# A change to a kernel

A Trainium2 kernel in Tile. Each change is traced through the code before it is run; then its result is given, and at the end why.

## The inputs

From the reference program:

~~~python
D_MODEL = 1024
BATCH = 1
SEQ = 512
DEPTH = 1
D_MIX = D_MODEL
ATTN_HEAD_DIM = 64
ATTN_HEADS = (D_MIX // 2) // ATTN_HEAD_DIM
ATTN_KV_HEADS = 2
ATTN_WIDTH = ATTN_HEADS * ATTN_HEAD_DIM
ATTN_KV_WIDTH = ATTN_KV_HEADS * ATTN_HEAD_DIM
WINDOW = 128
BLOCK = 128
ROPE_THETA = 10000.0
GLA_HEADS = 4
GLA_WIDTH = D_MIX - ATTN_WIDTH
GLA_DV = GLA_WIDTH // GLA_HEADS
GLA_DK = GLA_DV // 2
GLA_QK_WIDTH = GLA_HEADS * GLA_DK
GLA_GATE_RANK = 16
GLA_GATE_TAU = 16.0
GLA_CHUNK = 64
D_FF = 2816
PLE_DIM = 256
EPS = 1e-6
IN_SIZES = (ATTN_WIDTH, ATTN_KV_WIDTH, ATTN_KV_WIDTH,
            GLA_QK_WIDTH, GLA_QK_WIDTH, GLA_WIDTH, GLA_GATE_RANK, GLA_WIDTH)
D_IN = sum(IN_SIZES)
kernel_name = "hymba_swa_sink_gla_macaron_ple"
_drawn_inputs = setup_inputs
def setup_inputs(seed: int = 0) -> dict:
    key = jax.random.key(seed)
    ks = jax.random.split(key, 24)
    L, D, F = DEPTH, D_MODEL, D_FF
    def w(k, shape, fan_in):
        return jax.random.normal(k, shape, jnp.float32) * (fan_in ** -0.5)
    def gain(k, shape):
        return 1.0 + 0.05 * jax.random.normal(k, shape, jnp.float32)
    return {
        "x": jax.random.normal(ks[0], (BATCH, SEQ, D), jnp.float32),
        "p": jax.random.normal(ks[1], (L, BATCH, SEQ, PLE_DIM), jnp.float32),
        "ffn1_norm": gain(ks[2], (L, D)),
        "ffn1_w_gate": w(ks[3], (L, D, F), D),
        "ffn1_w_up": w(ks[4], (L, D, F), D),
        "ffn1_w_down": w(ks[5], (L, F, D), F),
        "mix_norm": gain(ks[6], (L, D)),
        "w_in": w(ks[7], (L, D, D_IN), D),
        "q_norm": gain(ks[8], (L, ATTN_HEAD_DIM)),
        "k_norm": gain(ks[9], (L, ATTN_HEAD_DIM)),
        "attn_sinks": 0.5 * jax.random.normal(ks[10], (L, ATTN_HEADS), jnp.float32),
        "gla_w_gate_up": w(ks[11], (L, GLA_GATE_RANK, GLA_QK_WIDTH), GLA_GATE_RANK),
        "gla_b_gate": 0.1 * jax.random.normal(ks[12], (L, GLA_QK_WIDTH), jnp.float32),
        "gla_out_norm": gain(ks[13], (L, GLA_DV)),
        "w_out": w(ks[14], (L, D_MIX, D), D_MIX),
        "ffn2_norm": gain(ks[15], (L, D)),
        "ffn2_w_gate": w(ks[16], (L, D, F), D),
        "ffn2_w_up": w(ks[17], (L, D, F), D),
        "ffn2_w_down": w(ks[18], (L, F, D), F),
        "ple_gate_norm": gain(ks[19], (L, D)),
        "ple_w_gate": w(ks[20], (L, D, D), D),
        "ple_w_proj": w(ks[21], (L, PLE_DIM, D), PLE_DIM),
        "ple_norm": gain(ks[22], (L, D)),
    }
def setup_inputs(seed=0):
    import zlib
    import numpy as np
    out = dict(_drawn_inputs(seed))
    spreads = {}
    factors = {'q_norm': 8.0,
     'k_norm': 8.0,
     'attn_sinks': 187.463,
     'gla_b_gate': 3.75,
     'gla_out_norm': 3.096,
     'ffn2_norm': 3.39,
     'ple_gate_norm': 20.548,
     'ple_norm': 8.035}
    for name, (base, spread) in spreads.items():
        noise = np.random.default_rng([zlib.crc32(name.encode()), seed]).standard_normal(out[name].shape)
        drawn = base * np.exp(spread * noise) if base else spread * noise
        out[name] = __import__('jax').numpy.asarray(drawn.astype(out[name].dtype))
    for name, factor in factors.items():
        out[name] = (out[name] * factor).astype(out[name].dtype)
    return out
~~~

## The kernel

This version passes the check below.

~~~python
from contextlib import ExitStack
import numpy as np
import concourse.bass as bass
from concourse import mybir
from concourse.masks import make_identity
F32 = mybir.dt.float32
F32R = mybir.dt.float32r
I32 = mybir.dt.int32
AF = mybir.ActivationFunctionType
ALU = mybir.AluOpType
AX = mybir.AxisListType
P = 128
S = 512
NT = S // P
D = 1024
KC = D // P
F = 2816
NF = F // P
EPS = 1e-6
NEG = -3.0e38
LEVELS = (64, 32, 16, 8, 4, 2, 1)
GROUPS = ((0, 8), (8, 16), (16, 22))
class Weights:
    def __init__(self, nc, rawp, ringp, ahead):
        self.nc, self.rawp, self.ringp, self.ahead = nc, rawp, ringp, ahead
        self.units, self.where, self.tiles = [], {}, {}
        self.done = self.loaded = 0
        self.raws = []
    def add(self, keys, shape, loads, views, after=None):
        for k in keys:
            self.where[k] = len(self.units)
        self.units.append((keys, shape, loads, views))
    def add_cols(self, name, w, c0, nf):
        keys = [(name, c0 // P + i) for i in range(nf)]
        src = w[:, c0:c0 + nf * P].rearrange("(k p) c -> p k c", p=P)
        self.add(keys, [P, KC, nf * P], [(slice(0, P), src)], [
            (lambda r, i=i: r[:, :, i * P:(i + 1) * P]) for i in range(nf)])
    def add_rows(self, name, w, k0, nk, c0, n, tag=None):
        src = w[k0 * P:(k0 + nk) * P, c0:c0 + n].rearrange("(k p) c -> p k c", p=P)
        keys = [(name, c0 if tag is None else tag, k0 + i) for i in range(0, nk, 2)]
        self.add(keys, [P, nk, n], [(slice(0, P), src)], [
            (lambda r, i=i: r[:, i:i + 2, :]) for i in range(0, nk, 2)])
    def load(self):
        nc = self.nc
        keys, shape, loads, views = self.units[self.loaded]
        n = shape[1] * shape[2]
        u = self.loaded
        self.loaded += 1
        raw_t = self.rawp.tile([P, 2048], F32, name=f"wraw{u}", tag="wraw")
        raw = raw_t[:, :n].rearrange("p (k c) -> p k c", k=shape[1])
        for sl, src in loads:
            d = raw
            if isinstance(sl, tuple):
                d, sl = raw[:, :, sl[1]], sl[0]
            nc.sync.dma_start(out=d[sl], in_=src)
        self.raws.append(raw)
    def split(self):
        nc = self.nc
        u = self.done
        while self.loaded <= u:
            self.load()
        keys, shape, loads, views = self.units[u]
        raw = self.raws[u]
        self.done += 1
        for i, (k, view) in enumerate(zip(keys, views)):
            v = view(raw)
            a, b = v.shape[1], v.shape[2]
            hi_t = self.ringp.tile([P, 1024], F32R, name=f"whi{u}_{i}", tag="whi")
            lo_t = self.ringp.tile([P, 1024], F32R, name=f"wlo{u}_{i}", tag="wlo")
            hi = hi_t[:, :a * b].rearrange("p (a b) -> p a b", a=a)
            lo = lo_t[:, :a * b].rearrange("p (a b) -> p a b", a=a)
            nc.scalar.copy(hi, v)
            nc.vector.tensor_sub(lo, v, hi.bitcast(F32))
            self.tiles[k] = (hi, lo)
    def get(self, key, ahead=None):
        want = min(self.where[key] + 1 + (self.ahead if ahead is None else ahead), len(self.units))
        while self.done < want:
            self.split()
        return self.tiles[key]
def hymba_kernel(tc, A, out):
    nc = tc.nc
    ctx = ExitStack()
    pool = lambda name, bufs=1, **kw: ctx.enter_context(tc.tile_pool(name=name, bufs=bufs, **kw))
    cst = pool("cst")
    xp = pool("xp")
    rawp = pool("rawp", 2)
    ringp = pool("ringp", 5)
    smp = pool("smp", 4)
    w4p = pool("w4p", 4)
    psp = pool("psp", 1, space=bass.MemoryType.PSUM)
    drp = pool("drp", 1, space=bass.MemoryType.DRAM)
    def psA(name):
        return psp.tile([P, 512], F32, name=name, tag="psA", bufs=2)
    def psT(name):
        return psp.tile([P, 512], F32, name=name, tag="psT", bufs=4)
    def psG(name):
        return psp.tile([P, 512], F32, name=name, tag="psG", bufs=2)
    def w4(name):
        return w4p.tile([P, 1024], F32, name=name, tag="w4")
    def small(name, n):
        return smp.tile([P, 16], F32, name=name, tag="sm", bufs=16)[:, :n]
    def mm(o, l, r, start, stop_, **kw):
        nc.tensor.matmul(o, lhsT=l, rhs=r, start=start, stop=stop_, **kw)
    def mm3(o, l, r, start, stop_):
        mm(o, l[0], r[0], start, False)
        mm(o, l[0], r[1], False, False)
        mm(o, l[1], r[0], False, stop_)
    idn = cst.tile([P, P], F32, name="idn")
    make_identity(nc, idn)
    nhalf = cst.tile([P, 16], F32, name="nhalf")
    nc.gpsimd.memset(nhalf, -0.5)
    def gain_tile(name):
        t = w4(f"gain_{name}")
        nc.gpsimd.dma_start(out=t, in_=A[name].partition_broadcast(P))
        return t
    hpool = ExitStack()
    hp = hpool.enter_context(tc.tile_pool(name="hp1", bufs=1, reuse_waits="tile"))
    h = [hp.tile([P, D], F32, name=f"h{t}") for t in range(NT)]
    W = Weights(nc, rawp, ringp, 4)
    def add_ffn(i):
        g, u, d = A[f"ffn{i}_w_gate"], A[f"ffn{i}_w_up"], A[f"ffn{i}_w_down"]
        for f0, f1 in GROUPS:
            for f in range(f0, f1, 2):
                W.add_cols(f"g{i}", g, f * P, 2)
                W.add_cols(f"u{i}", u, f * P, 2)
            for c0 in (0, 512):
                for f in range(f0, f1, 4):
                    W.add_rows(f"d{i}", d, f, min(4, f1 - f), c0, 512)
    W.add_rows("ple", A["ple_w_proj"], 0, 2, 0, 512)
    W.add_rows("ple", A["ple_w_proj"], 0, 2, 512, 512)
    add_ffn(1)
    win = A["w_in"]
    for k0 in (0, 4):
        ab = win[k0 * P:(k0 + 4) * P, :].rearrange("(k p) c -> p k c", p=P)
        W.add([("kvr", 0, k0), ("kvr", 0, k0 + 2)], [P, 4, 272],
              [((slice(0, P), slice(0, 256)), ab[:, :, 512:768]),
               ((slice(0, P), slice(256, 272)), ab[:, :, 1792:1808])],
              [lambda r: r[:, 0:2, :], lambda r: r[:, 2:4, :]])
    for k0 in (0, 4):
        W.add_rows("aq", win, k0, 4, 0, 512)
    W.add_cols("in", win, 768, 2)
    W.add_cols("in", win, 1024, 2)
    for k0 in (0, 4):
        W.add_rows("gv", win, k0, 4, 1280, 512)
    for k0 in (0, 4):
        W.add_rows("gog", win, k0, 4, 1808, 512)
    for c0 in (0, 512):
        wo = A["w_out"][:, c0:c0 + 512]
        W.add([("wo", c0, 0), ("wo", c0, 2)], [P, 4, 512],
              [(slice(g * 64, g * 64 + 64), wo[g * 256:(g + 1) * 256, :].rearrange("(k d) c -> d k c", d=64))
               for g in range(2)],
              [lambda r: r[:, 0:2, :], lambda r: r[:, 2:4, :]])
        W.add_rows("wo", A["w_out"], 4, 4, c0, 512)
    add_ffn(2)
    for c0 in (0, 512):
        for k0 in (0, 4):
            W.add_rows("pg", A["ple_w_gate"], k0, 4, c0, 512)
    def split_psum(hi, lo, ps):
        nc.scalar.copy(hi, ps)
        nc.vector.tensor_sub(lo, ps, hi.bitcast(F32))
    def rms_scale(ms, n, name):
        rs = small(f"rs_{name}", n)
        nc.gpsimd.tensor_tensor(rs, ms, nhalf[:, :n], op=ALU.pow)
        return rs
    def norm(t, gain, nT, name):
        nrm = w4(f"nrm_{name}{t}")
        ss = small(f"ss_{name}{t}", 2)
        for c in range(2):
            sl = slice(c * 512, c * 512 + 512)
            nc.scalar.activation(nrm[:, sl], h[t][:, sl], AF.Square, scale=1.0 / 32.0, accum_out=ss[:, c:c + 1])
        ms = small(f"ms_{name}{t}", 1)
        nc.vector.scalar_tensor_tensor(ms, ss[:, 0:1], EPS, ss[:, 1:2], ALU.add, ALU.add)
        rs = rms_scale(ms, 1, f"{name}{t}")
        nc.vector.scalar_tensor_tensor(nrm, h[t], rs, gain, ALU.mult, ALU.mult)
        for b in range(2):
            ps = psT(f"ntr_{name}{t}_{b}")
            for k in range(4):
                nc.tensor.transpose(ps[:, k * P:(k + 1) * P], nrm[:, (4 * b + k) * P:(4 * b + k + 1) * P], idn)
            psv = ps.rearrange("p (k c) -> p k c", k=4)
            dst = [x[:, 4 * b:4 * b + 4, t * P:(t + 1) * P] for x in nT]
            split_psum(dst[0], dst[1], psv)
    def norm_pair(p, name):
        return (p.tile([P, KC, S], F32R, name=f"nhi_{name}", tag="nhi"),
                p.tile([P, KC, S], F32R, name=f"nlo_{name}", tag="nlo"))
    def tokens(t):
        return slice(t * P, (t + 1) * P)
    def gemm_ts(ps, xT, t, tiles):
        n = len(tiles)
        for j, (wh, wl) in enumerate(tiles):
            for i in range(2):
                k = 2 * j + i
                mm3(ps, (xT[0][:, k, tokens(t)], xT[1][:, k, tokens(t)]), (wh[:, i, :], wl[:, i, :]),
                    k == 0, k == 2 * n - 1)
    def ffn(i, nT, p, done):
        first = True
        for f0, f1 in GROUPS:
            acts = {}
            for fa in range(f0, f1, 2):
                fs = (fa, fa + 1)
                wts = [(W.get((f"g{i}", f)), W.get((f"u{i}", f))) for f in fs]
                pss = [(psT(f"pg{i}_{f}"), psT(f"pu{i}_{f}")) for f in fs]
                halves = ((0, 256), (256, 512)) if first else ((0, 512),)
                first = False
                for a, b in halves:
                    for j in range(2):
                        for m in range(2):
                            wh, wl = wts[j][m]
                            for k in range(KC):
                                mm3(pss[j][m][:, a:b], (wh[:, k, :], wl[:, k, :]),
                                    (nT[0][:, k, a:b], nT[1][:, k, a:b]), k == 0, k == KC - 1)
                for j, f in enumerate(fs):
                    pg, pu = pss[j]
                    sg = p.tile([P, S], F32, name=f"sg{i}_{f}", tag="sg", bufs=2)
                    nc.scalar.activation(sg, pg, AF.Silu)
                    af = p.tile([P, S], F32, name=f"af{i}_{f}", tag="af", bufs=2)
                    nc.vector.tensor_mul(af, pu, sg)
                    ahi = p.tile([P, S], F32R, name=f"ahi{i}_{f}", tag="ahi", bufs=8)
                    alo = p.tile([P, S], F32R, name=f"alo{i}_{f}", tag="alo", bufs=8)
                    nc.scalar.copy(ahi, af)
                    nc.vector.tensor_sub(alo, af, ahi.bitcast(F32))
                    acts[f] = (ahi, alo)
            for c0 in (0, 512):
                tiles = [W.get((f"d{i}", c0, f)) for f in range(f0, f1, 2)]
                for t in range(NT):
                    ps = psA(f"pd{i}_{f0}_{c0}_{t}")
                    for j, (wh, wl) in enumerate(tiles):
                        for q in range(2):
                            f = f0 + 2 * j + q
                            ah, al = acts[f]
                            mm3(ps, (ah[:, tokens(t)], al[:, tokens(t)]), (wh[:, q, :], wl[:, q, :]),
                                f == f0, f == f1 - 1)
                    hs = h[t][:, c0:c0 + 512]
                    nc.vector.scalar_tensor_tensor(hs, ps, 0.5, hs, ALU.mult, ALU.add)
                    if c0 and f1 == NF:
                        done(t)
    emb_d = [drp.tile([P, D], F32, name=f"emb_d{t}") for t in range(NT)]
    nT1 = norm_pair(xp, "f1")
    with tc.tile_pool(name="plep", bufs=1, reuse_waits="tile") as plep:
        praw = plep.tile([P, NT, 256], F32, name="praw")
        nc.sync.dma_start(out=praw, in_=A["p"].rearrange("(t p) c -> p t c", p=P))
        W.load()
        nc.sync.dma_start(out=h[0], in_=A["x"][0:P, :])
        W.load()
        for t in range(1, NT):
            nc.sync.dma_start(out=h[t], in_=A["x"][t * P:(t + 1) * P, :])
        g1 = gain_tile("ffn1_norm")
        pT = (plep.tile([P, 2, S], F32R, name="pThi"), plep.tile([P, 2, S], F32R, name="pTlo"))
        for k in range(2):
            ps = psA(f"ptr{k}")
            for t in range(NT):
                nc.tensor.transpose(ps[:, tokens(t)], praw[:, t, k * P:(k + 1) * P], idn)
            split_psum(pT[0][:, k, :], pT[1][:, k, :], ps)
        wpe = [W.get(("ple", c0, 0), 0) for c0 in (0, 512)]
        for t in range(NT):
            norm(t, g1, nT1, "f1")
        eo = [plep.tile([P, D], F32, name=f"eo{t}") for t in range(NT)]
        sse = small("sse", 8)
        for c in range(2):
            sl = slice(c * 512, c * 512 + 512)
            for t in range(NT):
                ps = (psT, psA)[t % 2](f"pe{c}_{t}")
                gemm_ts(ps, pT, t, [wpe[c]])
                nc.scalar.activation(eo[t][:, sl], ps, AF.Square, scale=1.0 / 32.0,
                                     accum_out=sse[:, 2 * t + c:2 * t + c + 1])
                nc.vector.tensor_copy(eo[t][:, sl], ps)
        W.get(("u1", 0), 0)
        ple_g = gain_tile("ple_norm")
        sse = sse.rearrange("p (t c) -> p t c", c=2)
        ms = small("mse", 4)
        nc.vector.scalar_tensor_tensor(ms, sse[:, :, 0], EPS, sse[:, :, 1], ALU.add, ALU.add)
        rs = rms_scale(ms, 4, "e")
        for t in range(NT):
            nc.vector.scalar_tensor_tensor(eo[t], eo[t], rs[:, t:t + 1], ple_g, ALU.mult, ALU.mult)
            nc.gpsimd.dma_start(out=emb_d[t], in_=eo[t])
    def cload(name, shape, dtype=F32, src=None, dst=None):
        t = cst.tile(shape, dtype, name=f"c_{name}")
        nc.gpsimd.dma_start(out=t, in_=A[name] if src is None else src)
        return t
    amask = cload("amask", [P, 256])
    lmask = cload("lmask", [P, 7, 64], I32)
    tri = cload("tri", [P, P])
    wup = cst.tile([17, 256], F32, name="wup")
    nc.gpsimd.dma_start(out=wup[0:16, :], in_=A["gla_w_gate_up"])
    nc.gpsimd.dma_start(out=wup[16:17, :], in_=A["gla_b_gate"])
    sink = cload("attn_sinks", [P, 8], src=A["attn_sinks"].partition_broadcast(P))
    gdv = cload("gla_out_norm", [P, 128], src=A["gla_out_norm"].partition_broadcast(P))
    nsink = cst.tile([P, 8], F32, name="nsink")
    nc.vector.tensor_scalar_mul(nsink, sink, -1.0)
    gqk = cst.tile([P, 2, 64], F32, name="gqk")
    nc.gpsimd.dma_start(out=gqk[:, 0, :], in_=A["q_norm"].partition_broadcast(P))
    nc.gpsimd.dma_start(out=gqk[:, 1, :], in_=A["k_norm"].partition_broadcast(P))
    nc.vector.tensor_scalar_mul(gqk[:, 1, :], gqk[:, 1, :], 8.0)
    rtab = []
    for w in range(2):
        cs = cst.tile([P, NT, 64], F32, name=f"rc{w}")
        sn = cst.tile([P, NT, 64], F32, name=f"rsn{w}")
        nc.gpsimd.dma_start(out=cs, in_=A["rcos"].rearrange("(t p) c -> p t c", p=P))
        nc.gpsimd.dma_start(out=sn, in_=A["rsin"].rearrange("(t p) c -> p t c", p=P))
        gb = gqk[:, w, :]
        nc.vector.tensor_mul(cs, cs, gb.unsqueeze(1).broadcast_to([P, NT, 64]))
        for a, b in ((0, 32), (32, 0)):
            nc.vector.tensor_mul(sn[:, :, a:a + 32], sn[:, :, a:a + 32],
                                 gb[:, b:b + 32].unsqueeze(1).broadcast_to([P, NT, 32]))
        rtab.append((cs, sn))
    with tc.tile_pool(name="ffn1p", bufs=1, reuse_waits="tile") as fp:
        gm = gain_tile("mix_norm")
        nTm = norm_pair(xp, "mix")
        h_d = [drp.tile([P, D], F32, name=f"h_d{t}") for t in range(NT)]
        def after1(t):
            norm(t, gm, nTm, "mx")
            nc.sync.dma_start(out=h_d[t], in_=h[t])
        ffn(1, nT1, fp, after1)
    hpool.close()
    mx = tc.tile_pool(name="mixp", bufs=1, reuse_waits="tile")
    mp = mx.__enter__()
    araw = mp.tile([P, 4, S], F32, name="araw")
    gv = [mp.tile([P, 512], F32, name=f"gv{t}") for t in range(NT)]
    def t2(name):
        return mp.tile([P, 512], F32, name=name, tag="t2", bufs=6)
    def heads(x):
        return x.rearrange("p (a d) -> p a d", d=64)
    def head_scale(src, name):
        sq = t2(f"sq_{name}")
        nc.scalar.activation(sq, src, AF.Square)
        ss = small(f"qs_{name}", 8)
        nc.vector.reduce_sum(ss, heads(sq), AX.X)
        nc.vector.tensor_scalar_add(ss, ss, 64.0 * EPS)
        return rms_scale(ss, 8, f"q_{name}")
    def rotate(x, tab, wide, name):
        t1 = t2(f"r1_{name}")
        tt = t2(f"r2_{name}")
        cs, sn = tab
        nc.vector.tensor_mul(wide(t1, 0, 64), wide(x, 0, 64), cs(0, 64))
        nc.vector.tensor_mul(wide(tt, 0, 32), wide(x, 32, 32), sn(0, 32))
        nc.vector.tensor_mul(wide(tt, 32, 32), wide(x, 0, 32), sn(32, 32))
        nc.vector.tensor_add(t1, t1, tt)
        return t1
    kall = t2("kall")
    vr = mp.tile([P, NT, 144], F32, name="vr")
    tiles = [W.get(("kvr", 0, k)) for k in (0, 2, 4, 6)]
    for t in range(NT):
        ps = psA(f"kvr{t}")
        gemm_ts(ps[:, :272], nTm, t, tiles)
        nc.vector.tensor_copy(kall[:, tokens(t)], ps[:, 0:128])
        nc.scalar.copy(vr[:, t, :], ps[:, 128:272])
    rs = head_scale(kall, "k")
    kn = t2("kn")
    nc.vector.tensor_mul(heads(kn), heads(kall), rs.unsqueeze(2).broadcast_to([P, 8, 64]))
    kr = rotate(kn, [lambda a, n, x=x: x[:, :, a:a + n].unsqueeze(2).broadcast_to([P, NT, 2, n]) for x in rtab[1]],
                lambda x, a, n: x.rearrange("p (t h d) -> p t h d", t=NT, h=2)[:, :, :, a:a + n], "k")
    kT = mp.tile([P, S], F32, name="kT")
    ps = psT("ktr")
    for t in range(NT):
        nc.tensor.transpose(ps[:, tokens(t)], kr[:, tokens(t)], idn)
    nc.scalar.copy(kT, ps)
    glT = t2("glT")[0:17, :]
    nc.gpsimd.memset(glT, 1.0)
    ps = psG("gltr")
    for t in range(NT):
        nc.tensor.transpose(ps[0:16, tokens(t)], vr[:, t, 128:144], idn)
    nc.scalar.copy(glT[0:16, :], ps[0:16, :])
    la = w4("la")
    lb = w4("lb")
    for a in range(2):
        ps = psG(f"gx{a}")
        for b in range(2):
            mm(ps[:, b * 256:(b + 1) * 256], glT[:, tokens(2 * a + b)], wup, True, True)
        sl = slice(a * 512, a * 512 + 512)
        nc.scalar.activation(lb[:, sl], ps, AF.Abs)
        nc.scalar.activation(lb[:, sl], lb[:, sl], AF.Exp, scale=-1.0)
        nc.scalar.activation(lb[:, sl], lb[:, sl], AF.Ln, bias=1.0)
        nc.vector.scalar_tensor_tensor(la[:, sl], ps, 0.0, lb[:, sl], ALU.min, ALU.subtract)
    bT = mp.tile([P, 2, S], F32, name="bT")
    for a in range(2):
        ps = psG(f"cum{a}")
        for t in range(NT):
            mm(ps[:, tokens(t)], la[:, t * 256 + a * P:t * 256 + (a + 1) * P], tri, True, True)
        nc.scalar.copy(bT[:, a, :], ps)
    qTs = {}
    aq_tiles = [W.get(("aq", 0, k)) for k in (0, 2, 4, 6)]
    def queries(n):
        ps = psA(f"aq{n}")
        gemm_ts(ps, nTm, n, aq_tiles)
        rs = head_scale(ps, f"q{n}")
        qn = t2(f"qn{n}")
        qv = qn.rearrange("p (h g d) -> p g h d", h=4, g=2)
        src = ps.rearrange("p (g h d) -> p g h d", h=4, g=2)
        rb = rs.unsqueeze(2).broadcast_to([P, 8, 64])
        for g in range(2):
            nc.vector.tensor_mul(qv[:, g], src[:, g], rb[:, 4 * g:4 * g + 4, :])
        qr = rotate(qn, [lambda a, m, x=x: x[:, n, a:a + m].unsqueeze(1).broadcast_to([P, 8, m]) for x in rtab[0]],
                    lambda x, a, m: heads(x)[:, :, a:a + m], f"q{n}")
        ps = psT(f"qtr{n}")
        for k in range(4):
            nc.tensor.transpose(ps[:, tokens(k)], qr[:, tokens(k)], idn)
        qT = mp.tile([P, 512], F32, name=f"qT{n}", tag="qT", bufs=4)
        nc.scalar.copy(qT, ps)
        qTs[n] = qT.rearrange("p (a c) -> p a c", a=4)
    es_ = {}
    def scores(u):
        n, g = divmod(u, 2)
        gs = slice(g * 64, g * 64 + 64)
        k0 = (n - 1) * P if n else 0
        nk = 256 if n else 128
        e = mp.tile([P, 4, 256], F32, name=f"e{n}_{g}", tag="e", bufs=3)
        mxt = small(f"mx{n}_{g}", 4)
        den = small(f"den{n}_{g}", 4)
        for a in range(2):
            sc = psT(f"sc{n}_{g}_{a}").rearrange("p (a c) -> p a c", a=2)
            for b in range(2):
                mm(sc[:, b, :nk], qTs[n][gs, 2 * a + b, :], kT[gs, k0:k0 + nk], True, True)
            nc.vector.tensor_add(e[:, 2 * a:2 * a + 2, :nk], sc[:, :, :nk],
                                 amask[:, 256 - nk:].unsqueeze(1).broadcast_to([P, 2, nk]))
        nc.vector.reduce_max(mxt, e[:, :, :nk], AX.X)
        negm = small(f"nm{n}_{g}", 4)
        nc.vector.scalar_tensor_tensor(negm, mxt, -1.0, nsink[:, 4 * g:4 * g + 4], ALU.mult, ALU.min)
        es = small(f"es{n}_{g}", 4)
        nc.vector.tensor_add(es, negm, sink[:, 4 * g:4 * g + 4])
        nc.scalar.activation(es, es, AF.Exp)
        for a in range(4):
            nc.scalar.activation(e[:, a, :nk], e[:, a, :nk], AF.Exp, bias=negm[:, a:a + 1],
                                 accum_out=den[:, a:a + 1])
        nc.vector.tensor_add(den, den, es)
        rden = small(f"rd{n}_{g}", 4)
        nc.vector.reciprocal(rden, den)
        nc.vector.tensor_mul(e[:, :, :nk], e[:, :, :nk], rden.unsqueeze(2).broadcast_to([P, 4, nk]))
        es_[u] = e
    def weighted(u):
        n, g = divmod(u, 2)
        gs = slice(g * 64, g * 64 + 64)
        e = es_.pop(u)
        kbs = (0, 1) if n else (0,)
        pbs = []
        for kb in kbs:
            pt = psT(f"pt{n}_{g}_{kb}")
            for a in range(4):
                nc.tensor.transpose(pt[:, tokens(a)], e[:, a, kb * P:(kb + 1) * P], idn)
            pb = mp.tile([P, 512], F32, name=f"pb{n}_{g}_{kb}", tag="pb", bufs=4)
            (nc.scalar.copy if kb == 0 else nc.vector.tensor_copy)(pb, pt)
            pbs.append(pb)
        pv = psT(f"pv{n}_{g}")
        for kb in kbs:
            mm(pv[gs, :], vr[:, n - len(kbs) + 1 + kb, g * 64:g * 64 + 64], pbs[kb], kb == 0, kb == kbs[-1])
        nc.scalar.copy(araw[gs, :, tokens(n)], pv[gs].rearrange("p (a c) -> p a c", a=4))
    gqT = mp.tile([P, 2, S], F32, name="gqT")
    gkT = mp.tile([P, 2, S], F32, name="gkT")
    bF, qF, kF = (x.rearrange("p a s -> p (a s)") for x in (bT, gqT, gkT))
    def gla_qk(j):
        wh, wl = W.get(("in", 6 + j))
        ps = psA(f"gqk{j}")
        for k in range(KC):
            mm3(ps, (wh[:, k, :], wl[:, k, :]), (nTm[0][:, k, :], nTm[1][:, k, :]), k == 0, k == KC - 1)
        if j < 2:
            nc.scalar.activation(gqT[:, j, :], ps, AF.Copy, bias=0.0, scale=0.125)
        else:
            nc.scalar.copy(gkT[:, j - 2, :], ps)
    gv_tiles, gog_tiles, gog = [], [], []
    def gla_v(t):
        if not gv_tiles:
            gv_tiles.extend(W.get(("gv", 1280, k)) for k in (0, 2, 4, 6))
        ps = psA(f"gv_{t}")
        gemm_ts(ps, nTm, t, gv_tiles)
        nc.scalar.copy(gv[t], ps)
    def gla_gate(t):
        if not gog_tiles:
            gog_tiles.extend(W.get(("gog", 1808, k)) for k in (0, 2, 4, 6))
        ps = psA(f"gog_{t}")
        gemm_ts(ps, nTm, t, gog_tiles)
        g = mp.tile([P, 512], F32, name=f"gog{t}", tag="qT", bufs=4)
        nc.scalar.copy(g, ps)
        gog.append(g)
    Ac = [mp.tile([P, 8, 64], F32, name=f"Ac{p}") for p in range(2)]
    At = [w4(f"At{p}").rearrange("p (n c) -> p n c", c=P) for p in range(2)]
    def gla_clear():
        for p in range(2):
            nc.gpsimd.memset(Ac[p], 0.0)
            nc.gpsimd.memset(At[p][64:128, :, 0:64], 0.0)
    def gla_level(li):
        s = LEVELS[li]
        X = w4(f"X{s}")
        Xv, bv, kv, qv = (x.rearrange("p (n c) -> p n c", c=2 * s) for x in (X, bF, kF, qF))
        ref = bv[:, :, s - 1:s].broadcast_to([P, 512 // s, s])
        lo, hi = slice(0, s), slice(s, 2 * s)
        nc.vector.tensor_sub(Xv[:, :, lo], ref, bv[:, :, lo])
        nc.vector.tensor_sub(Xv[:, :, hi], bv[:, :, hi], ref)
        nc.scalar.activation(X, X, AF.Exp)
        nc.vector.tensor_mul(Xv[:, :, lo], Xv[:, :, lo], kv[:, :, lo])
        nc.vector.tensor_mul(Xv[:, :, hi], Xv[:, :, hi], qv[:, :, hi])
        for p in range(2):
            pr = slice(p * 64, p * 64 + 64)
            psv = psG(f"gr{s}_{p}").rearrange("p (n c) -> p n c", c=64)
            for n in range(8):
                if s == 64:
                    mm(psv[0:64, n, :], X[pr, n * P:n * P + 64], X[pr, n * P + 64:n * P + P], True, True)
                else:
                    for j in range(2):
                        x = X[pr, n * P + j * 64:n * P + j * 64 + 64]
                        mm(psv[j * 64:j * 64 + 64, n, :], x, x, True, True)
            if s == 64:
                nc.scalar.copy(At[p][0:64, :, 64:128], psv[0:64])
            else:
                nc.vector.copy_predicated(Ac[p], lmask[:, li - 1, :].unsqueeze(1).broadcast_to([P, 8, 64]), psv)
    def gla_diagonal():
        for p in range(2):
            pr = slice(p * 64, p * 64 + 64)
            psv = psG(f"gd_{p}").rearrange("p (n c) -> p n c", c=64)
            for n in range(8):
                for j in range(2):
                    sl = slice(n * P + j * 64, n * P + j * 64 + 64)
                    mm(psv[j * 64:j * 64 + 64, n, :], kF[pr, sl], qF[pr, sl], True, True)
            nc.vector.copy_predicated(Ac[p], lmask[:, 6, :].unsqueeze(1).broadcast_to([P, 8, 64]), psv)
    def gla_scores_out():
        for p in range(2):
            nc.scalar.copy(At[p][0:64, :, 0:64], Ac[p][0:64])
            nc.scalar.copy(At[p][64:128, :, 64:128], Ac[p][64:128])
    qb = mp.tile([P, 2, S], F32, name="qb")
    ebl = mp.tile([P, 8], F32, name="ebl")
    kdT = mp.tile([P, 3, 2, P], F32, name="kdT")
    St = [None] * NT
    def gla_decay():
        qbF = qb.rearrange("p a s -> p (a s)")
        bC = bF.rearrange("p (n c) -> p n c", c=P)
        nc.scalar.activation(qbF, bF, AF.Exp)
        nc.vector.tensor_copy(ebl, qbF.rearrange("p (n c) -> p n c", c=P)[:, :, P - 1])
        nc.vector.tensor_mul(qbF, qbF, qF)
        kd = w4("kd")
        kdC = kd.rearrange("p (n c) -> p n c", c=P)
        nc.vector.tensor_sub(kdC, bC[:, :, P - 1:P].broadcast_to([P, 8, P]), bC)
        nc.scalar.activation(kd, kd, AF.Exp)
        nc.vector.tensor_mul(kd, kd, kF)
        for c in range(3):
            ps = psG(f"kdt{c}")
            for a in range(2):
                nc.tensor.transpose(ps[:, a * P:(a + 1) * P], kdC[:, a * 4 + c, :], idn)
            nc.scalar.copy(kdT[:, c], ps[:, :256].rearrange("p (a c) -> p a c", a=2))
    def gla_state(c):
        dS = psG(f"dS{c}").rearrange("p (a c) -> p a c", c=P)
        for p in range(2):
            for a in range(2):
                hd = 2 * a + p
                mm(dS[p * 64:p * 64 + 64, a, :], kdT[:, c, a, p * 64:p * 64 + 64],
                   gv[c][:, hd * P:(hd + 1) * P], True, True)
        Sn = mp.tile([P, 2, P], F32, name=f"S{c}", tag="S", bufs=3)
        for a in range(2):
            if c == 0:
                nc.vector.tensor_copy(Sn[:, a, :], dS[:, a, :])
            else:
                nc.vector.scalar_tensor_tensor(Sn[:, a, :], St[c][:, a, :], ebl[:, a * 4 + c:a * 4 + c + 1],
                                               dS[:, a, :], ALU.mult, ALU.add)
        St[c + 1] = Sn
    ons = {}
    def gla_out(c):
        ops = [psT(f"o{c}_{p}").rearrange("p (a c) -> p a c", c=P) for p in range(2)]
        sq = t2(f"osq{c}")
        sqv = sq.rearrange("p (q a c) -> p q a c", q=2, a=2)
        for p in range(2):
            pr = slice(p * 64, p * 64 + 64)
            for a in range(2):
                hd = 2 * a + p
                mm(ops[p][:, a, :], At[p][:, a * 4 + c, :], gv[c][:, hd * P:(hd + 1) * P], True, c == 0)
                if c:
                    mm(ops[p][:, a, :], qb[pr, a, tokens(c)], St[c][pr, a, :], False, True)
            nc.scalar.activation(sqv[:, p], ops[p][:, 0:2, :], AF.Square)
        ss = small(f"oss{c}", 4)
        nc.vector.reduce_sum(ss, sq.rearrange("p (a c) -> p a c", c=P), AX.X)
        nc.vector.tensor_scalar(ss, ss, 1.0 / 128.0, EPS, ALU.mult, ALU.add)
        rs = rms_scale(ss, 4, f"o{c}")
        on = t2(f"on{c}")
        onv = on.rearrange("p (a q c) -> p q a c", q=2, a=2)
        for p in range(2):
            nc.vector.tensor_mul(onv[:, p], ops[p][:, 0:2, :],
                                 rs[:, 2 * p:2 * p + 2].unsqueeze(2).broadcast_to([P, 2, P]))
        ons[c] = on
    def gla_silu(c):
        g = gog[c]
        g4 = g.rearrange("p (a c) -> p a c", c=P)
        nc.scalar.activation(g, g, AF.Silu)
        nc.vector.tensor_mul(g4, g4, gdv.unsqueeze(1).broadcast_to([P, 4, P]))
    def gla_mix(c, mixT):
        on = ons[c]
        nc.vector.tensor_mul(on, on, gog[c])
        ps = psG(f"otr{c}")
        for k in range(4):
            nc.tensor.transpose(ps[:, tokens(k)], on[:, tokens(k)], idn)
        split_psum(mixT[0][:, 4:8, tokens(c)], mixT[1][:, 4:8, tokens(c)], ps.rearrange("p (k c) -> p k c", k=4))
    gla_clear()
    queries(0)
    queries(1)
    scores(0)
    queries(2)
    scores(1), weighted(0)
    scores(2), weighted(1)
    queries(3)
    scores(3), weighted(2)
    gla_qk(0)
    scores(4), weighted(3)
    gla_qk(1)
    scores(5), weighted(4)
    gla_qk(2)
    gla_qk(3)
    gla_decay()
    scores(6), weighted(5)
    gla_v(0)
    gla_level(0)
    scores(7), weighted(6)
    gla_v(1)
    gla_level(1)
    weighted(7)
    gla_v(2)
    gla_level(2)
    gla_v(3)
    gla_level(3)
    for c in range(3):
        gla_state(c)
    gla_gate(0)
    gla_level(4)
    gla_gate(1)
    gla_level(5)
    gla_gate(2)
    gla_level(6)
    gla_diagonal()
    gla_scores_out()
    gla_gate(3)
    mixT = norm_pair(xp, "mo")
    for c in range(NT):
        gla_silu(c)
    for t in range(NT):
        nc.scalar.copy(mixT[0][:, 0:4, tokens(t)], araw[:, :, tokens(t)])
        nc.vector.tensor_sub(mixT[1][:, 0:4, tokens(t)], araw[:, :, tokens(t)],
                             mixT[0][:, 0:4, tokens(t)].bitcast(F32))
    gla_out(0)
    gla_out(1)
    gla_mix(0, mixT)
    gla_out(2)
    gla_mix(1, mixT)
    gla_out(3)
    gla_mix(2, mixT)
    gla_mix(3, mixT)
    mx.__exit__(None, None, None)
    hp = hpool.enter_context(tc.tile_pool(name="hp2", bufs=1, reuse_waits="tile"))
    h = [hp.tile([P, D], F32, name=f"h2_{t}") for t in range(NT)]
    for t in range(NT):
        nc.gpsimd.dma_start(out=h[t], in_=h_d[t])
    with tc.tile_pool(name="ffn2p", bufs=1, reuse_waits="tile") as fp:
        g2 = gain_tile("ffn2_norm")
        nT2 = norm_pair(fp, "f2")
        for c0 in (0, 512):
            tiles = [W.get(("wo", c0, k)) for k in (0, 2, 4, 6)]
            for t in range(NT):
                ps = (psA, psT)[t // 2](f"wo{c0}_{t}")
                gemm_ts(ps, mixT, t, tiles)
                hs = h[t][:, c0:c0 + 512]
                nc.vector.tensor_add(hs, hs, ps)
                if c0:
                    norm(t, g2, nT2, "f2")
        g3 = gain_tile("ple_gate_norm")
        nT3 = norm_pair(xp, "pg")
        ffn(2, nT2, fp, lambda t: norm(t, g3, nT3, "pg"))
    with tc.tile_pool(name="outp", bufs=1, reuse_waits="tile") as op:
        emb = []
        for t in range(NT):
            e = op.tile([P, D], F32, name=f"emb{t}")
            nc.gpsimd.dma_start(out=e, in_=emb_d[t])
            emb.append(e)
        for c0 in (0, 512):
            tiles = [W.get(("pg", c0, k)) for k in (0, 2, 4, 6)]
            for t in range(NT):
                ps = psA(f"pgt{c0}_{t}")
                gemm_ts(ps, nT3, t, tiles)
                sg = op.tile([P, 512], F32, name=f"sgm{c0}_{t}", tag="sgm", bufs=3)
                nc.scalar.activation(sg, ps, AF.Sigmoid)
                nc.vector.tensor_mul(sg, sg, emb[t][:, c0:c0 + 512])
                nc.vector.tensor_add(sg, sg, h[t][:, c0:c0 + 512])
                nc.sync.dma_start(out=out[t * P:(t + 1) * P, c0:c0 + 512], in_=sg)
    hpool.close()
    ctx.close()
_INS = ["x", "p", "ffn1_norm", "ffn1_w_gate", "ffn1_w_up", "ffn1_w_down", "mix_norm", "w_in", "q_norm", "k_norm",
        "attn_sinks", "gla_w_gate_up", "gla_b_gate", "gla_out_norm", "w_out", "ffn2_norm", "ffn2_w_gate",
        "ffn2_w_up", "ffn2_w_down", "ple_gate_norm", "ple_w_gate", "ple_w_proj", "ple_norm"]
def _constants():
    f = np.float32
    inv = (f(10000.0) ** (-np.arange(0, 64, 2, dtype=f) / f(64))).astype(f)
    ang = np.arange(S, dtype=f)[:, None] * inv[None, :]
    cos, sin = np.cos(ang).astype(f), np.sin(ang).astype(f)
    i = np.arange(P)[:, None]
    j = np.arange(256)[None, :] - P
    rel = j - i
    amask = np.where((rel <= 0) & (rel > -128), 0.0, NEG).astype(f)
    lmask = np.zeros((P, 7, 64), np.int32)
    jj = (np.arange(P) % 64)[:, None]
    ii = np.arange(64)[None, :]
    for li, s in enumerate(LEVELS[1:]):
        lmask[:, li, :] = (jj // (2 * s) == ii // (2 * s)) & (jj % (2 * s) < s) & (ii % (2 * s) >= s)
    lmask[:, 6, :] = jj == ii
    tri = np.where(np.arange(P)[:, None] <= np.arange(P)[None, :], 1.0 / 16.0, 0.0).astype(f)
    return {"rcos": np.concatenate([cos, cos], 1), "rsin": np.concatenate([-sin, sin], 1),
            "amask": amask, "lmask": lmask, "tri": tri}
def build(nc, shapes, out):
    import concourse.tile as tile
    A = {}
    for name, (shape, dt) in shapes.items():
        ap = nc.dram_tensor(f"in_{name}_dram", shape, dt, kind="ExternalInput").ap()
        A[name] = ap
    with tile.TileContext(nc, schedule_with_timeline_sim=True) as tc:
        hymba_kernel(tc, A, out)
def kernel(**inputs):
    import concourse.bacc as bacc
    from concourse.bass_utils import run_bass_kernel_spmd
    nc = bacc.Bacc("TRN2", target_bir_lowering=False, num_devices=1)
    host = {}
    for name in _INS:
        a = np.ascontiguousarray(inputs[name])
        host[name] = a.reshape(a.shape[2:] if name == "p" else a.shape[1:])
    host.update(_constants())
    for k in ("gla_b_gate",):
        host[k] = host[k].reshape(1, -1)
    shapes = {k: (v.shape, mybir.dt.from_np(v.dtype)) for k, v in host.items()}
    out = nc.dram_tensor("out_0_dram", (1, S, D), F32, kind="ExternalOutput").ap()
    build(nc, shapes, out.rearrange("o s d -> (o s) d"))
    r = run_bass_kernel_spmd(nc, [{f"in_{k}_dram": v for k, v in host.items()}], core_ids=[0])
    return r.results[0]["out_0_dram"]
~~~

## The check

Each version is built for the chip and then run in the instruction-level simulator with its race detector on. The run must end, and the outputs must be finite and agree with the reference within bounds. A version can fail by a data race, a semaphore race, a deadlock, NaN or inf, wrong values, a read of memory that it has not written, or a refusal by the build. The simulator fills memory that was never written with NaN and refuses most reads of bytes that still belong to an earlier tile. Tile gives a tile its slot at its first write; tiles of one tag take their slots in the order in which the code first writes them, while other ready work may be reordered; a deadlock over slots is found when the kernel is built.

## Change 1, to the kernel above

~~~diff
--- before.py
+++ after.py
@@ -109,9 +109,9 @@
     make_identity(nc, idn)
     nhalf = cst.tile([P, 16], F32, name="nhalf")
     nc.gpsimd.memset(nhalf, -0.5)
-    def gain_tile(name):
+    def gain_tile(name, queue=nc.gpsimd):
         t = w4(f"gain_{name}")
-        nc.gpsimd.dma_start(out=t, in_=A[name].partition_broadcast(P))
+        queue.dma_start(out=t, in_=A[name].partition_broadcast(P))
         return t
     hpool = ExitStack()
     hp = hpool.enter_context(tc.tile_pool(name="hp1", bufs=1, reuse_waits="tile"))
@@ -155,12 +155,13 @@
     for c0 in (0, 512):
         for k0 in (0, 4):
             W.add_rows("pg", A["ple_w_gate"], k0, 4, c0, 512)
+    last_pow = [None]
     def split_psum(hi, lo, ps):
         nc.scalar.copy(hi, ps)
         nc.vector.tensor_sub(lo, ps, hi.bitcast(F32))
     def rms_scale(ms, n, name):
         rs = small(f"rs_{name}", n)
-        nc.gpsimd.tensor_tensor(rs, ms, nhalf[:, :n], op=ALU.pow)
+        last_pow[0] = nc.gpsimd.tensor_tensor(rs, ms, nhalf[:, :n], op=ALU.pow).ins
         return rs
     def norm(t, gain, nT, name):
         nrm = w4(f"nrm_{name}{t}")
@@ -172,8 +173,10 @@
         nc.vector.scalar_tensor_tensor(ms, ss[:, 0:1], EPS, ss[:, 1:2], ALU.add, ALU.add)
         rs = rms_scale(ms, 1, f"{name}{t}")
         nc.vector.scalar_tensor_tensor(nrm, h[t], rs, gain, ALU.mult, ALU.mult)
+        return t, nrm, nT, name
+    def norm_transpose(t, nrm, nT, name, bank=psG):
         for b in range(2):
-            ps = psT(f"ntr_{name}{t}_{b}")
+            ps = bank(f"ntr_{name}{t}_{b}")
             for k in range(4):
                 nc.tensor.transpose(ps[:, k * P:(k + 1) * P], nrm[:, (4 * b + k) * P:(4 * b + k + 1) * P], idn)
             psv = ps.rearrange("p (k c) -> p k c", k=4)
@@ -191,7 +194,7 @@
                 k = 2 * j + i
                 mm3(ps, (xT[0][:, k, tokens(t)], xT[1][:, k, tokens(t)]), (wh[:, i, :], wl[:, i, :]),
                     k == 0, k == 2 * n - 1)
-    def ffn(i, nT, p, done):
+    def ffn(i, nT, p, done, rest=None):
         first = True
         for f0, f1 in GROUPS:
             acts = {}
@@ -200,14 +203,16 @@
                 wts = [(W.get((f"g{i}", f)), W.get((f"u{i}", f))) for f in fs]
                 pss = [(psT(f"pg{i}_{f}"), psT(f"pu{i}_{f}")) for f in fs]
                 halves = ((0, 256), (256, 512)) if first else ((0, 512),)
-                first = False
                 for a, b in halves:
+                    if first and a and rest:
+                        rest()
                     for j in range(2):
                         for m in range(2):
                             wh, wl = wts[j][m]
                             for k in range(KC):
                                 mm3(pss[j][m][:, a:b], (wh[:, k, :], wl[:, k, :]),
                                     (nT[0][:, k, a:b], nT[1][:, k, a:b]), k == 0, k == KC - 1)
+                first = False
                 for j, f in enumerate(fs):
                     pg, pu = pss[j]
                     sg = p.tile([P, S], F32, name=f"sg{i}_{f}", tag="sg", bufs=2)
@@ -241,9 +246,9 @@
         W.load()
         nc.sync.dma_start(out=h[0], in_=A["x"][0:P, :])
         W.load()
+        g1 = gain_tile("ffn1_norm", nc.sync)
         for t in range(1, NT):
             nc.sync.dma_start(out=h[t], in_=A["x"][t * P:(t + 1) * P, :])
-        g1 = gain_tile("ffn1_norm")
         pT = (plep.tile([P, 2, S], F32R, name="pThi"), plep.tile([P, 2, S], F32R, name="pTlo"))
         for k in range(2):
             ps = psA(f"ptr{k}")
@@ -252,13 +257,14 @@
             split_psum(pT[0][:, k, :], pT[1][:, k, :], ps)
         wpe = [W.get(("ple", c0, 0), 0) for c0 in (0, 512)]
         for t in range(NT):
-            norm(t, g1, nT1, "f1")
+            norm_transpose(*norm(t, g1, nT1, "f1"), bank=psT)
+        start_pow = last_pow[0]
         eo = [plep.tile([P, D], F32, name=f"eo{t}") for t in range(NT)]
         sse = small("sse", 8)
         for c in range(2):
             sl = slice(c * 512, c * 512 + 512)
             for t in range(NT):
-                ps = (psT, psA)[t % 2](f"pe{c}_{t}")
+                ps = (psG, psA)[t % 2](f"pe{c}_{t}")
                 gemm_ts(ps, pT, t, [wpe[c]])
                 nc.scalar.activation(eo[t][:, sl], ps, AF.Square, scale=1.0 / 32.0,
                                      accum_out=sse[:, 2 * t + c:2 * t + c + 1])
@@ -272,6 +278,8 @@
         for t in range(NT):
             nc.vector.scalar_tensor_tensor(eo[t], eo[t], rs[:, t:t + 1], ple_g, ALU.mult, ALU.mult)
             nc.gpsimd.dma_start(out=emb_d[t], in_=eo[t])
+    consts = tc.issue_after(start_pow)
+    consts.__enter__()
     def cload(name, shape, dtype=F32, src=None, dst=None):
         t = cst.tile(shape, dtype, name=f"c_{name}")
         nc.gpsimd.dma_start(out=t, in_=A[name] if src is None else src)
@@ -302,13 +310,17 @@
             nc.vector.tensor_mul(sn[:, :, a:a + 32], sn[:, :, a:a + 32],
                                  gb[:, b:b + 32].unsqueeze(1).broadcast_to([P, NT, 32]))
         rtab.append((cs, sn))
+    consts.__exit__(None, None, None)
     with tc.tile_pool(name="ffn1p", bufs=1, reuse_waits="tile") as fp:
         gm = gain_tile("mix_norm")
         nTm = norm_pair(xp, "mix")
         h_d = [drp.tile([P, D], F32, name=f"h_d{t}") for t in range(NT)]
+        pend = []
         def after1(t):
-            norm(t, gm, nTm, "mx")
+            pend.append(norm(t, gm, nTm, "mx"))
             nc.sync.dma_start(out=h_d[t], in_=h[t])
+            if t:
+                norm_transpose(*pend[t - 1])
         ffn(1, nT1, fp, after1)
     hpool.close()
     mx = tc.tile_pool(name="mixp", bufs=1, reuse_waits="tile")
@@ -339,10 +351,12 @@
     vr = mp.tile([P, NT, 144], F32, name="vr")
     tiles = [W.get(("kvr", 0, k)) for k in (0, 2, 4, 6)]
     for t in range(NT):
+        if t == NT - 1:
+            norm_transpose(*pend[t])
         ps = psA(f"kvr{t}")
         gemm_ts(ps[:, :272], nTm, t, tiles)
         nc.vector.tensor_copy(kall[:, tokens(t)], ps[:, 0:128])
-        nc.scalar.copy(vr[:, t, :], ps[:, 128:272])
+        vr_copy = nc.scalar.copy(vr[:, t, :], ps[:, 128:272])
     rs = head_scale(kall, "k")
     kn = t2("kn")
     nc.vector.tensor_mul(heads(kn), heads(kall), rs.unsqueeze(2).broadcast_to([P, 8, 64]))
@@ -361,13 +375,16 @@
     nc.scalar.copy(glT[0:16, :], ps[0:16, :])
     la = w4("la")
     lb = w4("lb")
+    with tc.issue_after(vr_copy.ins):
+        exp_set = nc.scalar.preload_act_table_set("natural_log_exp_and_others")
     for a in range(2):
         ps = psG(f"gx{a}")
         for b in range(2):
             mm(ps[:, b * 256:(b + 1) * 256], glT[:, tokens(2 * a + b)], wup, True, True)
         sl = slice(a * 512, a * 512 + 512)
         nc.scalar.activation(lb[:, sl], ps, AF.Abs)
-        nc.scalar.activation(lb[:, sl], lb[:, sl], AF.Exp, scale=-1.0)
+        with tc.issue_after(exp_set.ins):
+            nc.scalar.activation(lb[:, sl], lb[:, sl], AF.Exp, scale=-1.0)
         nc.scalar.activation(lb[:, sl], lb[:, sl], AF.Ln, bias=1.0)
         nc.vector.scalar_tensor_tensor(la[:, sl], ps, 0.0, lb[:, sl], ALU.min, ALU.subtract)
     bT = mp.tile([P, 2, S], F32, name="bT")
@@ -381,10 +398,12 @@
     def queries(n):
         ps = psA(f"aq{n}")
         gemm_ts(ps, nTm, n, aq_tiles)
-        rs = head_scale(ps, f"q{n}")
+        aq = t2(f"aq_{n}")
+        nc.scalar.copy(aq, ps)
+        rs = head_scale(aq, f"q{n}")
         qn = t2(f"qn{n}")
         qv = qn.rearrange("p (h g d) -> p g h d", h=4, g=2)
-        src = ps.rearrange("p (g h d) -> p g h d", h=4, g=2)
+        src = aq.rearrange("p (g h d) -> p g h d", h=4, g=2)
         rb = rs.unsqueeze(2).broadcast_to([P, 8, 64])
         for g in range(2):
             nc.vector.tensor_mul(qv[:, g], src[:, g], rb[:, 4 * g:4 * g + 4, :])
@@ -471,6 +490,7 @@
         gog.append(g)
     Ac = [mp.tile([P, 8, 64], F32, name=f"Ac{p}") for p in range(2)]
     At = [w4(f"At{p}").rearrange("p (n c) -> p n c", c=P) for p in range(2)]
+    last_exp = [None]
     def gla_clear():
         for p in range(2):
             nc.gpsimd.memset(Ac[p], 0.0)
@@ -483,7 +503,7 @@
         lo, hi = slice(0, s), slice(s, 2 * s)
         nc.vector.tensor_sub(Xv[:, :, lo], ref, bv[:, :, lo])
         nc.vector.tensor_sub(Xv[:, :, hi], bv[:, :, hi], ref)
-        nc.scalar.activation(X, X, AF.Exp)
+        last_exp[0] = nc.scalar.activation(X, X, AF.Exp)
         nc.vector.tensor_mul(Xv[:, :, lo], Xv[:, :, lo], kv[:, :, lo])
         nc.vector.tensor_mul(Xv[:, :, hi], Xv[:, :, hi], qv[:, :, hi])
         for p in range(2):
@@ -574,7 +594,8 @@
     def gla_silu(c):
         g = gog[c]
         g4 = g.rearrange("p (a c) -> p a c", c=P)
-        nc.scalar.activation(g, g, AF.Silu)
+        with tc.issue_after(last_exp[0].ins):
+            nc.scalar.activation(g, g, AF.Silu)
         nc.vector.tensor_mul(g4, g4, gdv.unsqueeze(1).broadcast_to([P, 4, P]))
     def gla_mix(c, mixT):
         on = ons[c]
@@ -644,6 +665,7 @@
     with tc.tile_pool(name="ffn2p", bufs=1, reuse_waits="tile") as fp:
         g2 = gain_tile("ffn2_norm")
         nT2 = norm_pair(fp, "f2")
+        pend2 = []
         for c0 in (0, 512):
             tiles = [W.get(("wo", c0, k)) for k in (0, 2, 4, 6)]
             for t in range(NT):
@@ -652,10 +674,17 @@
                 hs = h[t][:, c0:c0 + 512]
                 nc.vector.tensor_add(hs, hs, ps)
                 if c0:
-                    norm(t, g2, nT2, "f2")
+                    pend2.append(norm(t, g2, nT2, "f2"))
+                    if t:
+                        norm_transpose(*pend2[t - 1])
         g3 = gain_tile("ple_gate_norm")
         nT3 = norm_pair(xp, "pg")
-        ffn(2, nT2, fp, lambda t: norm(t, g3, nT3, "pg"))
+        pend3 = []
+        def after2(t):
+            pend3.append(norm(t, g3, nT3, "pg"))
+            if t:
+                norm_transpose(*pend3[t - 1])
+        ffn(2, nT2, fp, after2, lambda: norm_transpose(*pend2[NT - 1]))
     with tc.tile_pool(name="outp", bufs=1, reuse_waits="tile") as op:
         emb = []
         for t in range(NT):
@@ -665,6 +694,8 @@
         for c0 in (0, 512):
             tiles = [W.get(("pg", c0, k)) for k in (0, 2, 4, 6)]
             for t in range(NT):
+                if c0 == 0 and t == NT - 1:
+                    norm_transpose(*pend3[t])
                 ps = psA(f"pgt{c0}_{t}")
                 gemm_ts(ps, nT3, t, tiles)
                 sg = op.tile([P, 512], F32, name=f"sgm{c0}_{t}", tag="sgm", bufs=3)
~~~

### Trace

1. Hunks in diff order.
- `gain_tile` takes a `queue`; g1 (tag w4) now loads from `nc.sync`, ahead of `h[1..3]`.
- `rms_scale` keeps the pow in `last_pow`.
- `norm` stops after `nrm` (tag w4, 4 slots) and returns `t, nrm, nT, name`; `norm_transpose` does the transposes in psG (2 banks) by default.
- `ffn` gains `rest`, called before half (256, 512) of the first group; `first = False` moves below the loop.
- f1 transposes stay in psT; the pe products move from psT/psA to psG/psA.
- The constants block sits in `issue_after(start_pow)`.
- `after1`, the wo loop and `after2` transpose tile t-1. Tile 3 is left to kvr t=3, `rest`, and pgt t=3.
- A table preload goes after `vr_copy`; Exp goes after the preload.
- `queries` copies ps to `aq_{n}` (tag t2, 6 slots).
- Silu goes after `last_exp`.

2. Does every nT column get its write before its read? f1: `norm_transpose(*norm(...), bank=psT)` covers t=0..3 before `ffn(1, ...)`. mix: `after1(0)` transposes nothing, `after1(1)` tile 0, `after1(3)` tile 2; kvr reads `tokens(t)` for t=0,1,2, and at t=3 `norm_transpose(*pend[t])` stands before `gemm_ts`. The later whole-width reader `gla_qk` follows. `pend[3]` is `(3, nrm, nTm, "mx")`, matching the parameters. All of nTm is written before its reads.

3. ffn2: in the wo loop with c0=512, t=1,2,3 transpose tiles 0,1,2. The first half reads columns 0:256, tiles 0 and 1. At a=256 `first` is still True, because its reset moved below the halves loop, so `rest()` writes tile 3, then the second half reads 256:512. Later groups have one half with a=0, so `rest` runs once. ffn1 passes None. For pg, tiles 0..2 come from `after2`, and tile 3 at c0=0, t=3 before its gemm; c0=512 reads finished columns.

4. Does `rest` touch a bank that carries an open group? pss hold four psT banks; `rest` uses psG. The second half's first matmul clears written-bits over its bank, but half (0,256) had already ended its accumulation with k == KC-1. Cleared bits leave data alone, as the Trainium skill's PSUM page states, so the finished half survives.

5. Banks: psA 2 + psT 4 + psG 2 = 8, unchanged. The pe loop opens psG for t=0,2 and psA for t=1,3; each is read by a Square and a `tensor_copy`, then released. psG's next users are the mx transposes, two tiles per norm, each freed by its `split_psum`. At kvr, ntr_mx3 takes psG twice, then gltr. None of these waits on a later psG tile.

6. w4 ring, 4 slots, with the held `nrm`. Start: g1, nrm0, nrm1, nrm2; nrm3 takes nrm0's slot, whose transposes come earlier in code. mix: gm, n0, n1, n2; n3 needs n0 free, and `after1(1)` transposed it. Then la, lb, At0, At1 take the slots of n1, n2, gm and n3 as they free; n3's last reader is at kvr t=3, before la in code. f2: g2, n0, n1, n2; n3 takes n0's, g3 takes n1's (transposed at t=2), pg0 takes n2's, and pg1 and pg2 use g2's and n3's, freed by norm 3 and by `rest`. pg3 reuses the slot freed by pg0, transposed at `after2(1)`. No tile waits for a reader that comes after itself.

7. Slots of xp: nTm shares tag nhi (one slot) with nT1. Its first write comes in `after1(1)`, in the last down projection, after every gate/up read of nT1. nT3 replaces mixT, whose readers are the wo gemms, finished before ffn2's tail. Neither holds the other.

8. Pools closed early: is the late transpose of tile 3 after `hpool.close()` or the close of ffn2p a stale read? It reads `nrm` in w4p and `idn` in cst, and writes nTm or nT3 in xp, all of which stay open; h[3] was read in `norm` before the close.

9. Weight ring, 5 slots of whi/wlo: kvr holds four tiles until the gemm for t=3, which now needs ScalarE copies of ntr_mx3, emitted after splits for further units. Could such a split, short of a slot, stand in front of those copies? Its slot is free only once the kvr matmuls, which must follow the copies, have been scheduled; other ready work may be placed first. The aq case has the same shape: queries(2) needs psA freed by reads emitted after blocked splits, while aq tiles are held. `rest` is alike: gate/up tiles are held and its psG copies are ready work. The ring order itself contains no cycle.

10. t2: queries now makes aq, sq, qn, r1, r2, five per call, against 6 slots. The preceding ones are kall, sq_k, kn, r1_k, r2_k, glT. Each first write in turn needs only tiles whose readers lie earlier: kall is read by sq_k and kn, sq_k and r2_k end before the queries in code, and glT ends at the gx matmuls. aq is written by `nc.scalar.copy(aq, ps)` over all 512 columns, then read by Square and by the two multiplications. The view `p (g h d) -> p g h d` matches the former one on ps, so values are the same. The VectorE inputs start at partition 0, and the growth in SBUF is zero because the tag exists.

11. `issue_after(start_pow)`: start_pow is f1's pow for t=3, saved before "e" overwrites `last_pow`. It depends on x, g1's pool order and psT, none of them from the constants, so the edges run forward only. Edges are NoSync on the same engine; data order still comes from Tile's tracking. VectorE work in the block gets none.

12. Preload: after the last `vr_copy` on ScalarE, and Exp after it. Values do not rely on it: the ScalarE page says a compiler pass puts a load before each activation that needs one, and that abs and copy are filler in every set. Whether the named preload call is accepted by the builder is not shown. Ln follows Exp by data on lb.

13. Silu after `last_exp[0].ins`: gla_level(6) has run by then, so the value is not None. That Exp needs X1, which needs w4 and bT, never gog. Forward again.

14. g1 by sync: plain fp32 to fp32, no cast, which is legal on the hardware queue; the step-0 source is a repeated read, which the DMA page allows. It stands after two raw loads that fill two free slots, so nothing blocks it.

15. Weighing: every moved read has its write ahead of it, and each ring closes. The riskiest new access is kvr t=3 and its twins, closed by `norm_transpose(*pend[t])` before the gemm. What remains is the weight ring with ScalarE copies, and the unseen builder calls. The forecast is a pass.

Verdict before the run: it passes the check (chance of passing: 85 in 100).

### Result

The version passed the check.

## Why change 1 passed

A near version deadlocked:

~~~text
DeadlockException: Deadlock detected!
Tile wraw54_4762 (needed by I-4763, InstDMACopy from kernel.py::55) is waiting for a slot of tag 'wraw' of pool 'rawp' (bufs=2); all of that tag's slots are held by wraw52_4556, wraw53_4566.
Tile whi52_1_4562 (needed by I-4564, InstTensorCopy from kernel.py::72) is waiting for a slot of tag 'whi' of pool 'ringp' (bufs=5); all of that tag's slots are held by whi50_0_4434, whi50_1_4438, whi51_0_4444, whi51_1_4448, whi52_0_4558.
Tile ntr_f23_0_4882 (needed by I-4883, InstMatmult from kernel.py::181) is waiting for a slot of tag 'psT' of pool 'psp' (bufs=4); all of that tag's slots are held by pg2_0_4782, pg2_1_4784, pu2_0_4783, pu2_1_4785.
[cut]
~~~

From that version to this one:

~~~diff
--- before.py
+++ after.py
@@ -175,7 +175,7 @@
         nc.vector.scalar_tensor_tensor(nrm, h[t], rs, gain, ALU.mult, ALU.mult)
         return t, nrm, nT, name
-    def norm_transpose(t, nrm, nT, name):
+    def norm_transpose(t, nrm, nT, name, bank=psG):
         for b in range(2):
-            ps = psT(f"ntr_{name}{t}_{b}")
+            ps = bank(f"ntr_{name}{t}_{b}")
             for k in range(4):
                 nc.tensor.transpose(ps[:, k * P:(k + 1) * P], nrm[:, (4 * b + k) * P:(4 * b + k + 1) * P], idn)
@@ -258,5 +258,5 @@
         wpe = [W.get(("ple", c0, 0), 0) for c0 in (0, 512)]
         for t in range(NT):
-            norm_transpose(*norm(t, g1, nT1, "f1"))
+            norm_transpose(*norm(t, g1, nT1, "f1"), bank=psT)
         start_pow = last_pow[0]
         eo = [plep.tile([P, D], F32, name=f"eo{t}") for t in range(NT)]
~~~

The place most likely to break is `rest()` between the two halves of ffn2's first pair. There `pss` holds pg2_0, pu2_0, pg2_1 and pu2_1, which are all four psT slots. They are released only after the second half, and its matmuls read `nT[0][:, k, a:b]` for columns 256 to 512. Columns 384 to 512 are tile 3, which `norm_transpose(*pend2[NT - 1])` writes inside `rest()`.

With `bank=psG` the transposes use the two psG slots. Those were last used by earlier transposes, whose `split_psum` reads depend on nothing in this ffn. The copies run, the second half runs, and psT is released.

The near version wrote `ps = psT(...)`. Its message shows ntr_f23_0 waiting for psT held by exactly those four tiles: a cycle. The rule comes from the check's text (a slot is taken at first write) and the message. The other two waits follow. whi50 and whi51 are units g2 and u2 of the first pair, still needed by the second half, and whi52_0 of the next pair holds the fifth slot, so whi52_1 gets no slot; wraw52 and wraw53 stay held, so wraw54 waits.

The f1 call keeps `bank=psT`, but it stands before any ffn opens `pss`.

The trace in hindsight. The forecast was right. Step 4 came nearest, with "pss hold four psT banks; rest uses psG", but it asked only about written-bits. The slot cycle that this choice of bank avoids was not spelled out, and step 15 credited the order of `norm_transpose` before the gemm, which the near version has too. Step 9 looked at slots of the weight ring and touched `rest` only in passing.

Step 9 rested on the stated freedom to place other ready work first, and step 12 left open whether the builder accepts `preload_act_table_set`; the pass settles both for this build. Nothing here shows a run on a chip: not run.

To carry over. When work is moved into the middle of a loop whose open accumulators fill every slot of a PSUM tag, check that the moved work draws from another tag if those accumulators' remaining matmuls read what it writes.
